# A change to a kernel

A Trainium2 kernel in raw Bass. Each change is traced through the code before it is run; then its result is given, and at the end why.

## The inputs

From the reference program:

~~~python
D_MODEL = 1024
BATCH = 1
SEQ = 512
DEPTH = 2
DEC_BATCH = 1
DEC_SEQ = 256
PAST_LEN = 128
N_MEM = 256
EPS = 1e-6
S5_WIDTH = D_MODEL // 2
S5_GROUP = 16
S5_GROUPS = S5_WIDTH // S5_GROUP
S5_STATE = 64
GLA_HEADS = 4
GLA_DV = (D_MODEL // 2) // GLA_HEADS
GLA_DK = GLA_DV // 2
GLA_RANK = 16
GLA_TAU = 16.0
GLA_CHUNK = 64
GLA_QK = GLA_HEADS * GLA_DK
GLA_V = GLA_HEADS * GLA_DV
EV_COLS = S5_WIDTH + 2 * GLA_QK + 2 * GLA_V + 2 * GLA_RANK
EV_SPLITS = (S5_WIDTH, S5_WIDTH + GLA_QK, S5_WIDTH + 2 * GLA_QK,
             S5_WIDTH + 2 * GLA_QK + GLA_V, S5_WIDTH + 2 * GLA_QK + 2 * GLA_V)
DIFF_HEADS = 8
DIFF_DK = 64
DIFF_DV = 2 * DIFF_DK
Q_BLOCK = 128
X_HEADS = 4
X_DH = D_MODEL // X_HEADS
D_FF = 4 * D_MODEL
N_EVEN = (DEPTH + 1) // 2
N_ODD = DEPTH // 2
kernel_name = "hybrid_s5_gla_diffattn_encoder"
~~~

The reference program's inputs, by name, type and shape:

~~~text
x_prompt: float32 [1, 512, 1024]
x_sample: float32 [1, 256, 1024]
mem_prompt: float32 [1, 256, 1024]
mem_sample: float32 [1, 256, 1024]
norm_mix: float32 [2, 1024]
norm_cross: float32 [2, 1024]
norm_mem: float32 [2, 1024]
norm_mlp: float32 [2, 1024]
ev_w_in: float32 [1, 1024, 2080]
ev_w_out: float32 [1, 1024, 1024]
s5_lambda_re: float32 [1, 2, 32, 64]
s5_lambda_im: float32 [1, 2, 32, 64]
s5_log_step: float32 [1, 2, 32]
s5_b_re: float32 [1, 2, 32, 64, 16]
s5_b_im: float32 [1, 2, 32, 64, 16]
s5_c_re: float32 [1, 2, 32, 16, 64]
s5_c_im: float32 [1, 2, 32, 16, 64]
s5_d: float32 [1, 32, 16]
s5_w_glu: float32 [1, 512, 512]
gla_w_gate: float32 [1, 2, 16, 256]
gla_b_gate: float32 [1, 2, 256]
gla_norm: float32 [1, 128]
od_w_in: float32 [1, 1024, 3072]
od_w_out: float32 [1, 1024, 1024]
diff_q_norm: float32 [1, 64]
diff_k_norm: float32 [1, 64]
diff_lambda_q1: float32 [1, 64]
diff_lambda_k1: float32 [1, 64]
diff_lambda_q2: float32 [1, 64]
diff_lambda_k2: float32 [1, 64]
diff_norm: float32 [1, 128]
x_w_q: float32 [2, 1024, 1024]
x_w_kv: float32 [2, 1024, 2048]
x_w_o: float32 [2, 1024, 1024]
x_q_norm: float32 [2, 256]
x_k_norm: float32 [2, 256]
mlp_w1: float32 [2, 1024, 4096]
mlp_w2: float32 [2, 4096, 1024]
~~~

## The kernel

This version passes the check below. Parts that the changes do not touch are left out, as marked.

~~~python
import math
from collections import deque
from contextlib import ExitStack
from itertools import zip_longest
import numpy as np
import concourse.bass as bass
from concourse import mybir
F32 = mybir.dt.float32
F32R = mybir.dt.float32r
U8 = mybir.dt.uint8
ALU = mybir.AluOpType
ACT = mybir.ActivationFunctionType
AX = mybir.AxisListType
P = 128
D = 1024
KT = D // P
TP, TS = 512, 256
T = TP + TS
TT = T // P
M = 512
# ... lines 21 to 25 left out
G, NS, GC = 32, 64, 16
SC = 8
NCH = T // SC
GB = 8
NB = G // GB
LAG = 2 * SC - 1
POS = SC + 2
GH, DK, DV, CH = 4, 64, 128, 64
NC12 = T // CH
# ... lines 35 to 62 left out
        self.sem = ctx.enter_context(nc.semaphore(name))
# ... lines 64 to 69 left out
class Chain:
    def __init__(self, sig):
        self.sig = sig
        self.n = 0
        self.eng = None
        self.reg = None
    def start(self, eng):
        self.eng, self.n = eng, 0
# ... lines 78 to 83 left out
    def __call__(self, ins):
        ins.then_inc(self.sig.sem, 1)
        if self.reg is None:
            self.n += 1
            self.eng.wait_ge(self.sig.sem, self.sig.base + self.n)
        else:
            self.in_loop += 1
            self.eng.wait_ge(self.sig.sem, self.reg * self.per + (self.sig.base + self.n + self.in_loop))
    def close(self):
        self.sig.base += self.n
        self.n = 0
def build(nc, params, x_in, mem_in, wt_in, wglu_in, wgate_in, bc_in, tab_in, u_dram, y_dram, k_dram, v_dram, qk_dram, vog_dram,
          lr_dram, out):
    ctx = ExitStack()
    with ctx:
        def sb(name, shape, dt=F32, on=ctx):
            return on.enter_context(nc.sbuf_tensor(name, shape, dt))
        def sig(name):
            return Signal(ctx, nc, name)
        par = sb("par", [P, NPAR])
        x = sb("x", [P, KT, T])
        gains = sb("gains", [P, 16])
        ps = ctx.enter_context(nc.psum_tensor("ps", [P, 8, 512], F32))
        def pcol(name, lo=0, n=None):
            a, w = COLS[name]
            return par[:, a + lo:a + lo + (w if n is None else n)]
        ident, ones, ones64 = pcol("ident"), pcol("ones"), pcol("ones64")
        def banks(b, n=T):
            return ps[:, b:b + 2, :].rearrange("p b n -> p (b n)")[:, 0:n]
        dchain = sig("dchain")
        achain = sig("achain")
        dve_chain, act_chain = Chain(dchain), Chain(achain)
        wl_tail = [sig(f"wl{i}") for i in range(NRAW)]
        yd, lr_parked = sig("yd"), sig("lr_parked")
        wh_tail, wr_tail, td_tail = sig("wh"), sig("wr"), sig("td")
        over = ExitStack()
        wlo = sb("wlo", [P, NRAW, KT, P], F32R, on=over)
        over.close()
        wraw = sb("wraw", [P, NRAW, KT, P])
        whi = sb("whi", [P, 4, KT, P], F32R)
        over = ExitStack()
        mix_h = sb("mix_h", [P, KT, T], F32R, on=over)
        mix_l = sb("mix_l", [P, KT, T], F32R, on=over)
        over.close()
        in_hP = sb("in_hP", [P, KT, TP], F32R)
        in_lP = sb("in_lP", [P, KT, TP], F32R)
        def mixer_in():
            NHI = 3
            NT = NT_MIX
            NAT = 4
            fs = ExitStack()
            in_h, in_l = mix_h, mix_l
            mem = sb("mix_mem", [P, KT, TP], on=fs)
            ymem = sb("mix_ymem", [P, TP], on=fs)
            lr = sb("lr", [32, T], on=fs)
            ub = sb("mix_u", [P, 4, T], on=fs)
            sm = sb("s5small", [P, 25, G], on=fs)
            names = ["step", "zr", "zi", "kk", "r", "rh", "sin", "sinh", "cos", "mag", "r8", "lbr", "lbi", "nr", "den", "cr",
                     "ci", "t0", "t1", "t2", "t3", "p2r", "p2i", "p4r", "p4i"]
            S = {n: sm[:, i, :] for i, n in enumerate(names)}
            fine = sb("s5fine", [P, 2, G, 17], on=fs)
            coarse = sb("s5coarse", [P, 2, 6, G], on=fs)
            bbar = sb("bbar", [P, 2, G, GC], on=fs)
            cc = sb("cc", [P, 2, G, GC], on=fs)
            qf = sb("qf", [P, 2, POS, G], on=fs)
            qr = sb("qr", [P, 2, SC, G], on=fs)
            tabs = sb("s5tabs", [P, 2 * (SC + 1) * G + 2 * G * GC], on=fs)
            pw = tabs[:, 0:2 * (SC + 1) * G].rearrange("p (i n g) -> p i n g", i=2, g=G)
            bin_ = tabs[:, 2 * (SC + 1) * G:].rearrange("p (i g c) -> p i g c", i=2, g=G)
            spare2 = [tabs[:, T * i:T * i + T] for i in range(2)]
            dd = sb("dd", [GC, G, GC], on=fs)
            chunkmask = sb("chunkmask", [P, NCH], on=fs)
            cl = sb("cl", [P, 2, GB, POS, GC], on=fs)
            vv = sb("vv", [P, 2, GB, P], on=fs)
            rot = [sb(n, [P, GB, NCH], on=fs) for n in ("rot_re", "rot_im")]
            sq3 = sb("sq3", [P, 3, T], on=fs)
            stage = sb("stage", [P, 3, T], on=fs)
# ... lines 161 to 171 stand in the diff
            tmpA = [spare2[0], vvf[:, 0, 0:T], vvf[:, 1, 0:T], spare2[1]]
            ysb, ge, yg = sq3[:, 0, :], sq3[:, 1, :], sq3[:, 2, :]
            pair = [sq3[:, 0, :], sq3[:, 1, :], sq3[:, 2, :], vvf[:, 0, 0:T]]
            y0 = sq3[:, 0, :]
            stf = stage[:, :, :].rearrange("p k t -> p (k t)")
            vsf = vst[:, :, :].rearrange("p k t -> p (k t)")
            square = [stage[:, 0, :], stage[:, 1, :], stage[:, 2, :], cl[:, 0].rearrange("p g n c -> p (g n c)")[:, 0:T]]
            early = [ubf[:, TP * i:TP * i + TP] for i in range(6)] + [vsf[:, TP * i:TP * i + TP] for i in range(2)]
            mbuf = [vst[:, 0, 0:TP], vst[:, 1, 0:TP], stage[:, 0, 0:TP], stage[:, 1, 0:TP]]
            par_l, bc_l = sig("m_par"), sig("m_bc")
            xl = [sig(f"m_x{i}") for i in range(4)]
            wl = [sig(f"m_w{i}") for i in range(NRAW)]
            wh, wr, td, tf = sig("m_wh"), sig("m_wr"), sig("m_td"), sig("m_tf")
            p_in, p_out = sig("m_pin"), sig("m_pout")
            zeros = sig("m_zeros")
            sqd, acd, ssum, sroot, an, ah, ar = (sig(f"m_{n}") for n in ("sqd", "acd", "ssum", "sroot", "an", "ah", "ar"))
            dec_ready = sig("m_dec")
            ud, t_v, vt_done, vt_ready, cl_ready, lag_done, rt_copied, rt_ready, m_loaded = (sig(f"m_{n}") for n in (
                "ud", "tv", "vtd", "vtr", "cl", "lag", "rtc", "rtr", "ml"))
            bu_done, st_ready, y_done, y_copied, y_e, y_e2, yg_ready = (sig(f"m_{n}") for n in (
                "bu", "st", "yd", "yc", "ye", "ye2", "ygr"))
            vtile, vcopied = sig("m_vt"), sig("m_vc")
            ul = [sig(f"m_ul{i}") for i in range(2)]
            meml, msq, msum, mroot, man, mah, mar = (sig(f"m_mem{n}") for n in ("l", "sq", "sum", "root", "an", "ah", "ar"))
            parked = [sig(f"m_park{i}") for i in range(3)]
            v_parked = [sig(f"m_vpark{i}") for i in range(2)]
            def is_v(n):
                return 8 <= n < 12
            parks = list(range(4, 16))
            def n_parked(s, n):
                return 16 * sum(1 for t in parks if t < n and t % 3 == s and not is_v(t))
            def g3(a):
                return a.rearrange("p (g j) -> p g j", j=NCH)
            def bc_g(a, n):
                return a.unsqueeze(2).to_broadcast([P, a.shape[1], n])
            def tt(o, a, b, op):
                dve_chain(nc.vector.tensor_tensor(o, a, b, op))
            def ts(o, a, s1, s2, op0, op1=None):
                dve_chain(nc.vector.tensor_scalar(o, a, s1, s2, op0, op1) if op1 is not None
                          else nc.vector.tensor_scalar(o, a, s1, s2, op0))
            def cmul(dr, di, ar_, ai, br, bi, t, conj=False, done=None):
                nc.vector.tensor_tensor(t[0], ar_, br, ALU.mult)
                nc.vector.tensor_tensor(t[1], ai, bi, ALU.mult)
                nc.vector.tensor_tensor(t[2], ar_, bi, ALU.mult)
                dve_chain(nc.vector.tensor_tensor(t[3], ai, br, ALU.mult))
                nc.vector.tensor_tensor(dr, t[0], t[1], ALU.add if conj else ALU.subtract)
                if conj:
                    last = nc.vector.tensor_tensor(di, t[3], t[2], ALU.subtract)
                else:
                    last = nc.vector.tensor_tensor(di, t[3], t[2], ALU.add)
                if done is None:
                    dve_chain(last)
                else:
                    last.then_inc(done.sem, 1)
            def load_weight(eng, n):
                eng.dma_start(wraw[:, n % NRAW, :, :], wt_in[WT["ev"] + n].rearrange("p (k n) -> p k n", k=KT)).then_inc(wl[n % NRAW].sem, 16)
            def load_next(eng, n):
                if n + NRAW < NT:
                    load_weight(eng, n + NRAW)
                else:
                    m = n + NRAW - NT
                    eng.dma_start(wraw[:, n % NRAW, :, :], wt_in[WT["kv0"] + KV_ORDER[m]].rearrange("p (k n) -> p k n", k=KT))\
                        .then_inc(wl_tail[n % NRAW].sem, 16)
            def load_u(sp, b):
                src = u_dram[P * b:P * b + P].rearrange("(g c) s j -> s c g j", c=GC)
                for s in range(SC):
                    sp.dma_start(u2[b % 2][GC * s:GC * s + GC], src[s]).then_inc(ul[b % 2].sem, 16)
            def load_mt(eng, b, lo=0, hi=SC):
                eng.wait_ge(rt_ready.sem, b + 1)
# ... lines 241 to 247 stand in the diff
                dst = y_dram[P * b:P * b + P].rearrange("(g c) t j -> t c g j", c=GC)
                for s in range(SC):
                    sp.dma_start(dst[s], g3(yg)[GC * s:GC * s + GC]).then_inc(yd.sem, 16)
            def park(sp, n):
                if n == NT - 1:
                    sp.wait_ge(tf.sem, 2 * NT)
                    sp.dma_start(lr_dram, lr[:, :]).then_inc(lr_parked.sem, 16)
                if n not in parks:
                    return
                if is_v(n):
                    sp.wait_ge(vcopied.sem, n - 7)
                    sp.dma_start(vog_dram[:, 0:4 * T].rearrange("p (j n) -> p j n", n=GH * DV)[:, :, (n - 8) * P:(n - 7) * P],
                                 vst[:, n % 2, :].rearrange("p (j n) -> p j n", n=P)).then_inc(v_parked[n % 2].sem, 16)
                else:
                    sp.wait_ge(tf.sem, 2 * n + 2)
                    dst = qk_dram[:, (n - 4) * T:(n - 3) * T] if n < 8 else vog_dram[:, (n - 8) * T:(n - 7) * T]
                    sp.dma_start(dst, stage[:, n % 3, :]).then_inc(parked[n % 3].sem, 16)
            def pe_tile(pe, n):
                if n < NAT:
                    pe.wait_ge(wl[n % NRAW].sem, 16 * (n // NRAW + 1))
                else:
                    pe.wait_ge(wr.sem, n - NAT + 1)
                if n == NAT:
                    pe.wait_ge(ar.sem, KT)
                m = 32 if n == NT - 1 else P
                for z, (lo, hi) in enumerate(((0, TP), (TP, T))):
                    if n >= 1:
                        pe.wait_ge(tf.sem, 2 * n - 1 + z)
                    for k in range(KT):
                        if n == 0 and z == 0:
                            pe.wait_ge(an.sem, k + 1)
                        if n < NAT:
                            last = nc.tensor.matmul(ps[:, z, 0:hi - lo], wraw[:, n % NRAW, k, :], x[:, k, lo:hi],
                                                    start=(k == 0), stop=(k == KT - 1))
                            continue
                        for j, (w_, x_) in enumerate(((whi[:, n % NHI], in_h), (whi[:, n % NHI], in_l), (wlo[:, n % NRAW], in_h))):
                            last = nc.tensor.matmul(ps[0:m, z, 0:hi - lo], w_[:, k, 0:m], x_[:, k, lo:hi],
                                                    start=(k == 0 and j == 0), stop=(k == KT - 1 and j == 2))
                    last.then_inc(td.sem, 1)
            def pe_zeros():
                w_, x_ = mix_h[:, 0, 0:P], mix_h[:, 1, 0:TP]
                w32, x32 = w_.bitcast(F32), x_.bitcast(F32)
                wide = mix_h[:, 0:2, 0:256]
                for i in range(5):
                    nc.tensor.matmul(ps[:, 7, :], w_, x_, start=(i == 0), stop=(i == 4))
                for i in range(6):
                    nc.tensor.matmul(ps[:, 6 + i % 2, :], w_, x_, start=True, stop=True)
                for i in range(5):
                    nc.tensor.matmul(ps[0:64, 7, :], w_[:, 0:64], x_, start=True, stop=True)
                for i in range(5):
                    nc.tensor.matmul(ps[0:32, 7, :], w_[:, 0:32], x_, start=True, stop=True)
                for i in range(5):
                    nc.tensor.matmul(ps[:, 7, :].rearrange("p (a b) -> p a b", a=2), w_, wide, start=True, stop=True)
                for i in range(6):
                    nc.tensor.matmul(ps[:, 6 + i % 2, 0:256], w_, x_[:, 0:256], start=True, stop=True)
                for i in range(2):
                    nc.tensor.matmul(ps[:, 7, :], w32, x32, start=True, stop=True)
            def pe_turn_v(pe, n):
                if not is_v(n):
                    return
                pe.wait_ge(tf.sem, 2 * n + 2)
                if n > 8:
                    pe.wait_ge(vcopied.sem, n - 8)
                for j in range(TT):
                    last = nc.tensor.transpose(banks(2)[:, j * P:(j + 1) * P], stage[:, n % 3, j * P:(j + 1) * P], ident)
                last.then_inc(vtile.sem, 1)
            def pe_vt(pe, b):
                pe.wait_ge(t_v.sem, b + 1)
                for i in range(2):
                    if i == 1 and b > 0:
                        pe.wait_ge(y_copied.sem, b)
                    for g in range(GB):
                        last = nc.tensor.transpose(banks(6 - 2 * i, 1024)[:, g * P:(g + 1) * P], vv[:, i, g, :], ident)
                    last.then_inc(vt_done.sem, 1)
            def pe_lag(pe, b):
                pe.wait_ge(cl_ready.sem, b + 1)
                pe.wait_ge(vt_ready.sem, 2 * b + 2)
                for g in range(GB):
                    for z in range(2):
                        rows = slice(NS * z, NS * z + NS)
                        lo = 0 if z == 0 else 2
                        for i in range(2):
                            last = nc.tensor.matmul(banks(4 + 2 * z, 1024)[0:GC, g * P:(g + 1) * P], bbar[rows, i, GB * b + g, :],
                                                    cl[rows, i, g, lo:lo + SC, :].rearrange("p n c -> p (n c)"),
                                                    start=(i == 0), stop=(i == 1))
                last.then_inc(lag_done.sem, 1)
            def pe_bu(pe, b):
                pe.wait_ge(ul[b % 2].sem, 16 * SC * (b // 2 + 1))
                if b == 0:
                    pe.wait_ge(rt_ready.sem, 1)
                else:
                    pe.wait_ge(vt_ready.sem, 2 * b + 2)
                for i in range(2):
                    for g in range(GB):
                        o = banks(4 + 2 * i, 1024)[:, g * P:g * P + NCH]
                        nc.tensor.matmul(o[0:NS], vT[:, i, g, 0:NS], u2[b % 2][:, g, :], start=True, stop=True)
                        last = nc.tensor.matmul(o[NS:P], vT[:, i, g, NS:P], u2[b % 2][:, g, ::-1], start=True, stop=True)
                last.then_inc(bu_done.sem, 1)
            def pe_y(pe, b):
                pe.wait_ge(m_loaded.sem, 16 * SC * (b + 1))
# ... lines 348 to 354 stand in the diff
                last.then_inc(y_done.sem, 1)
            def high(a, n):
                if n < NAT or n >= NT:
                    return
                a.wait_ge(wl[n % NRAW].sem, 16 * (n // NRAW + 1))
                if n >= NAT + NHI:
                    a.wait_ge(td.sem, 2 * (n - NHI + 1))
                nc.scalar.activation(whi[:, n % NHI, :, :], wraw[:, n % NRAW, :, :], ACT.Copy).then_inc(wh.sem, 1)
            def act_tile(a, n):
                high(a, n + NHI - 1)
                for z, (lo, hi) in enumerate(((0, TP), (TP, T))):
                    a.wait_ge(td.sem, 2 * n + 1 + z)
                    src = ps[:, z, 0:hi - lo]
                    if n < 4:
                        dst, src = (ub[:, n, :].rearrange("p (s j) -> p s j", s=SC)[:, :, lo // SC:hi // SC],
                                    src.rearrange("p (j s) -> p s j", s=SC))
                    elif n == NT - 1:
                        dst, src = lr[:, lo:hi], ps[0:32, z, 0:hi - lo]
                    else:
                        dst = stage[:, n % 3, lo:hi]
                        if z == 0 and n >= 7:
                            if is_v(n - 3):
                                a.wait_ge(vtile.sem, n - 10)
                            else:
                                a.wait_ge(parked[n % 3].sem, n_parked(n % 3, n))
                    nc.scalar.activation(dst, src, ACT.Copy, scale=float(DK ** -0.5) if n in (4, 5) else 1.0).then_inc(tf.sem, 1)
                load_next(a, n)
                if n == NT - 1:
                    for i in range(4):
                        a.dma_start(mem[:, 2 * i:2 * i + 2, :], mem_in[256 * i:256 * i + 256].rearrange("(k p) t -> p k t", p=P))\
                            .then_inc(xl[i].sem, 16)
            def act_v(a, n):
                if not is_v(n):
                    return
                a.wait_ge(vtile.sem, n - 7)
                if n >= 10:
                    a.wait_ge(v_parked[n % 2].sem, 16 * ((n - 8) // 2))
                nc.scalar.activation(vst[:, n % 2, :], banks(2), ACT.Copy).then_inc(vcopied.sem, 1)
            def act_vt(a, b):
                for i in range(2):
                    a.wait_ge(vt_done.sem, 2 * b + i + 1)
                    if b == 0 and i == 0:
                        a.wait_ge(ud.sem, 16 * 4)
                    nc.scalar.activation(vT[:, i, :, :].rearrange("p g c -> p (g c)"), banks(6 - 2 * i, 1024), ACT.Copy)\
                        .then_inc(vt_ready.sem, 1)
            def act_dec(a, b):
                for g in range(GB):
                    last = nc.scalar.activation(g3(dec)[:, g, :], chunkmask[:, :], ACT.Copy, scale=S["r8"][:, GB * b + g:GB * b + g + 1])
                last.then_inc(dec_ready.sem, 1)
            def high_tail(a, n):
                s_ = (NT + n) % NRAW
                a.wait_ge(wl_tail[s_].sem, 16)
                nc.scalar.activation(whi[:, (n + 3) % 4, :, :], wraw[:, s_, :, :], ACT.Copy).then_inc(wh_tail.sem, 1)
            def low_tail(v, n):
                s_ = (NT + n) % NRAW
                v.wait_ge(wh_tail.sem, n + 1)
                nc.vector.tensor_tensor(wlo[:, s_, :, :], wraw[:, s_, :, :], whi[:, (n + 3) % 4, :, :].bitcast(F32), ALU.subtract)\
                    .then_inc(wr_tail.sem, 1)
            def act_mem(a, k):
                a.wait_ge(man.sem, k + 1)
                nc.scalar.activation(in_hP[:, k, :], mbuf[k % len(mbuf)], ACT.Copy).then_inc(mah.sem, 1)
            lagf = banks(4, 1024)[0:GC].rearrange("c (g n d) -> c g n d", g=GB, n=SC)
            lagb = banks(6, 1024)[0:GC].rearrange("c (g n d) -> c g n d", g=GB, n=SC)
            def act_rt(a, b):
# ... lines 419 to 426 stand in the diff
                    a.wait_ge(yg_ready.sem, b)
                yp = banks(4, 1024).rearrange("p (g j) -> p g j", j=P)[:, :, 0:NCH]
                nc.scalar.activation(g3(ge), yp, ACT.Square, scale=math.sqrt(0.044715))
                nc.scalar.activation(g3(ysb), yp, ACT.Copy).then_inc(y_copied.sem, 1)
            def act_tanh(a, b):
                a.wait_ge(y_e.sem, b + 1)
                nc.scalar.activation(ge, ge, ACT.Tanh, scale=math.sqrt(2.0 / math.pi)).then_inc(y_e2.sem, 1)
            def low(v, n):
                if n >= NT:
                    return
                v.wait_ge(wh.sem, n - NAT + 1)
                nc.vector.tensor_tensor(wlo[:, n % NRAW, :, :], wraw[:, n % NRAW, :, :], whi[:, n % NHI, :, :].bitcast(F32), ALU.subtract)\
                    .then_inc(wr.sem, 1)
            def dve_vv(v, b):
                spare = stf if b == 0 else ubf
                tc = [spare[:, GB * P * i:GB * P * i + GB * P] for i in range(2)]
                for h in range(2):
                    hs = slice(GB * b + 4 * h, GB * b + 4 * h + 4)
                    bb = [bbar[:, i, hs, :].unsqueeze(2).to_broadcast([P, 4, SC, GC]) for i in range(2)]
                    qq = [qr[:, i, :, hs].rearrange("p n g -> p g n").unsqueeze(3).to_broadcast([P, 4, SC, GC]) for i in range(2)]
                    ta = [t_[:, 512 * j:512 * j + 4 * P].rearrange("p (g n c) -> p g n c", g=4, n=SC) for t_ in tc for j in range(2)]
                    o = [vv[:, i, 4 * h:4 * h + 4, :].rearrange("p g (n c) -> p g n c", n=SC) for i in range(2)]
                    cmul(o[0], o[1], bb[0], bb[1], qq[0], qq[1], ta, done=t_v if h else None)
            def dve_cl(v, b, halves=(0, 1)):
                spare = stf if b == 0 else tmpA[0]
                tmp = spare[:, 0:4 * POS * GC].rearrange("p (g n c) -> p g n c", g=4, n=POS)
                if b > 0:
                    v.wait_ge(y_done.sem, b)
                for h in halves:
                    hs = slice(GB * b + 4 * h, GB * b + 4 * h + 4)
                    cb = [cc[:, i, hs, :].unsqueeze(2).to_broadcast([P, 4, POS, GC]) for i in range(2)]
                    qb = [qf[:, i, :, hs].rearrange("p n g -> p g n").unsqueeze(3).to_broadcast([P, 4, POS, GC]) for i in range(2)]
                    o = [cl[:, i, 4 * h:4 * h + 4] for i in range(2)]
                    for i, op in ((0, ALU.add), (1, ALU.subtract)):
                        nc.vector.tensor_tensor(o[i], cb[0], qb[i], ALU.mult)
                        dve_chain(nc.vector.tensor_tensor(tmp, cb[1], qb[1 - i], ALU.mult))
                        last = nc.vector.tensor_tensor(o[i], o[i], tmp, op)
                        if h == 1 and i == 1:
                            last.then_inc(cl_ready.sem, 1)
                        else:
                            dve_chain(last)
            def dve_rot(v, b):
                gs = slice(GB * b, GB * b + GB)
                four = [t_.rearrange("p (g a c) -> p g a c", g=GB, c=16) for t_ in spare2]
                o = [t_[:, :, :].rearrange("p g (a c) -> p g a c", c=16) for t_ in rot]
                f = [fine[:, i, gs, 0:16].unsqueeze(2).to_broadcast([P, GB, 6, 16]) for i in range(2)]
                c = [coarse[:, i, :, gs].rearrange("p a g -> p g a").unsqueeze(3).to_broadcast([P, GB, 6, 16]) for i in range(2)]
                nc.vector.tensor_tensor(o[0], f[0], c[0], ALU.mult)
                nc.vector.tensor_tensor(four[0], f[1], c[1], ALU.mult)
                nc.vector.tensor_tensor(o[1], f[0], c[1], ALU.mult)
                dve_chain(nc.vector.tensor_tensor(four[1], f[1], c[0], ALU.mult))
                nc.vector.tensor_tensor(o[0], o[0], four[0], ALU.subtract)
# ... lines 479 to 486 stand in the diff
                bur = banks(4, 1024).rearrange("p (g j) -> p g j", j=P)[:, :, 0:NCH]
                bui = banks(6, 1024).rearrange("p (g j) -> p g j", j=P)[:, :, 0:NCH]
                er, ei = rot[0][:, :, :], rot[1][:, :, :]
                cmul(g3(z_[0]), g3(z_[1]), bur, bui, er, ei, [g3(t_) for t_ in tmpA], conj=True)
            def dve_scan(v, b):
                er, ei = rot[0][:, :, :], rot[1][:, :, :]
                v.wait_ge(dec_ready.sem, b + 1)
                for i in range(2):
                    ins = nc.vector.tensor_tensor_scan(out=z_[i], data0=dec, data1=z_[i], initial=0.0, op0=ALU.mult, op1=ALU.add)
                dve_chain(ins)
                nc.vector.tensor_tensor(g3(tmpA[0]), g3(z_[0]), er, ALU.mult)
                nc.vector.tensor_tensor(g3(tmpA[1]), g3(z_[1]), ei, ALU.mult)
                nc.vector.tensor_tensor(g3(tmpA[2]), g3(z_[0]), ei, ALU.mult)
                dve_chain(nc.vector.tensor_tensor(g3(tmpA[3]), g3(z_[1]), er, ALU.mult))
            def dve_states(v, b):
                for i, op in ((0, ALU.subtract), (1, ALU.add)):
                    o, a_, b_ = g3(z_[i]), g3(tmpA[2 * i]), g3(tmpA[2 * i + 1])
                    nc.vector.tensor_tensor(o[0:NS, :, 1:NCH], a_[0:NS, :, 0:NCH - 1], b_[0:NS, :, 0:NCH - 1], op)
                    dve_chain(nc.vector.tensor_tensor(o[NS:P, :, 0:NCH - 1], a_[NS:P, :, NCH - 2::-1], b_[NS:P, :, NCH - 2::-1], op))
                    nc.vector.memset(o[0:NS, :, 0:1], 0.0)
                    nc.vector.memset(o[NS:P, :, NCH - 1:NCH], 0.0)
                    nc.vector.memset(o[0:NS, :, TP // SC:TP // SC + 1], 0.0)
                    last = nc.vector.memset(o[NS:P, :, TP // SC - 1:TP // SC], 0.0)
                last.then_inc(st_ready.sem, 1)
            def dve_gelu(v, b):
                v.wait_ge(y_copied.sem, b + 1)
                nc.vector.scalar_tensor_tensor(ge, ge, 1.0, ysb, ALU.add, ALU.mult).then_inc(y_e.sem, 1)
            def dve_gelu_end(v, b):
                v.wait_ge(y_e2.sem, b + 1)
                if b > 0:
                    v.wait_ge(yd.sem, 16 * SC * b)
                nc.vector.scalar_tensor_tensor(yg, ge, 1.0, ysb, ALU.add, ALU.mult).then_inc(yg_ready.sem, 1)
            def dve_mem_root(v):
                bank, to = ps[:, 4, :], ymem[:, :]
                v.wait_ge(mroot.sem, 1)
                dve_chain(nc.vector.scalar_tensor_tensor(bank, bank, float(D * EPS), to, ALU.add, ALU.mult))
                dve_chain(nc.vector.scalar_tensor_tensor(bank, bank, -0.5 / D, to, ALU.mult, ALU.mult))
                dve_chain(nc.vector.scalar_tensor_tensor(to, bank, 1.5, to, ALU.add, ALU.mult))
            def dve_mem_apply(v, k):
                if k % 2 == 0:
                    v.wait_ge(xl[k // 2].sem, 32)
                if k in (2, 3):
                    v.wait_ge(parked[k - 2].sem, n_parked(k - 2, NT))
                if k >= len(mbuf):
                    v.wait_ge(mar.sem, k - len(mbuf) + 1)
                nc.vector.scalar_tensor_tensor(mbuf[k % len(mbuf)], mem[:, k, :], pcol("mem0", k, 1), ymem[:, :], ALU.mult, ALU.mult)\
                    .then_inc(man.sem, 1)
            def dve_mem_residue(v, k):
                v.wait_ge(mah.sem, k + 1)
                nc.vector.tensor_tensor(in_lP[:, k, :], mbuf[k % len(mbuf)], in_hP[:, k, :].bitcast(F32), ALU.subtract).then_inc(mar.sem, 1)
            TILES = [(6, 7), (8, 9, 10), (11, 12, 13), (14, 15, 16)]
            with nc.Block() as block:
                @block.sync
                def _(sp):
                    sp.dma_start(par[:, :], params).then_inc(par_l.sem, 16)
                    for i in range(4):
                        sp.dma_start(x[:, 2 * i:2 * i + 2, :], x_in[256 * i:256 * i + 256].rearrange("(k p) t -> p k t", p=P))\
                            .then_inc(xl[i].sem, 16)
                    sp.dma_start(ubf[:, 0:6 * TP].rearrange("p (k t) -> p k t", t=TP), mem_in[0:6 * P].rearrange("(k p) t -> p k t", p=P))\
                        .then_inc(meml.sem, 16)
                    sp.dma_start(vsf[:, 0:2 * TP].rearrange("p (k t) -> p k t", t=TP), mem_in[6 * P:8 * P].rearrange("(k p) t -> p k t", p=P))\
                        .then_inc(meml.sem, 16)
                    load_weight(sp, 0)
                    load_weight(sp, 1)
                    sp.dma_start(bin_[:, :, :, :], bc_in[0:2].rearrange("i p (g c) -> p i g c", c=GC)).then_inc(bc_l.sem, 16)
                    sp.dma_start(cc[:, :, :, :], bc_in[2:4].rearrange("i p (g c) -> p i g c", c=GC)).then_inc(bc_l.sem, 16)
                    lo = TAB["chunkmask"][0]
                    sp.dma_start(chunkmask[:, :], tab_in[:, lo:lo + NCH]).then_inc(bc_l.sem, 16)
                    for n in range(2, NRAW):
                        load_weight(sp, n)
                    for n in range(4):
                        sp.wait_ge(tf.sem, 2 * n + 2)
                        sp.dma_start(u_dram[P * n:P * n + P].rearrange("p s j -> p (s j)"), ub[:, n, :]).then_inc(ud.sem, 16)
# ... lines 560 to 587 left out
                def _(pe):
                    pe.wait_ge(zeros.sem, 1)
                    pe_zeros()
                    for i in range(4):
                        pe.wait_ge(acd.sem, i + 1)
                        nc.tensor.matmul(ps[:, 2, :], ones, pair[i][:, 0:512], start=(i == 0), stop=(i == 3))
                        last = nc.tensor.matmul(ps[:, 3, 0:TS], ones, pair[i][:, 512:T], start=(i == 0), stop=(i == 3))
# ... lines 595 to 632 left out
                def _(a):
# ... lines 634 to 659 left out
                    for k in range(KT):
                        a.wait_ge(an.sem, k + 1)
                        nc.scalar.activation(in_h[:, k, :], x[:, k, :], ACT.Copy).then_inc(ah.sem, 1)
# ... lines 663 to 702 left out
                def _(v):
# ... lines 704 to 709 left out
                    ts(S["kk"], S["zi"], 1.0 / (2 * math.pi), MAGIC, ALU.mult, ALU.add)
                    ts(S["kk"], S["kk"], -MAGIC, None, ALU.add)
                    dve_chain(nc.vector.scalar_tensor_tensor(S["r"], S["kk"], -TWO_PI_HI, S["zi"], ALU.mult, ALU.add))
                    dve_chain(nc.vector.scalar_tensor_tensor(S["r"], S["kk"], -TWO_PI_LO, S["r"], ALU.mult, ALU.add))
# ... lines 714 to 717 left out
                    ts(S["cos"], S["t0"], -2.0, 1.0, ALU.mult, ALU.add)
                    tt(S["lbr"], S["mag"], S["cos"], ALU.mult)
                    tt(S["lbi"], S["mag"], S["sin"], ALU.mult)
                    ts(S["nr"], S["lbr"], -1.0, None, ALU.add)
                    tt(S["t0"], pcol("lre"), pcol("lre"), ALU.mult)
                    tt(S["t1"], pcol("lim"), pcol("lim"), ALU.mult)
                    tt(S["den"], S["t0"], S["t1"], ALU.add)
# ... lines 725 to 728 left out
                    for i in range(4):
                        v.wait_ge(sqd.sem, 2 * i + 2)
                        nc.vector.tensor_tensor(pair[i], square[2 * i % 4], square[2 * i % 4 + 1], ALU.add).then_inc(acd.sem, 1)
# ... lines 732 to 745 left out
                    dve_chain(nc.vector.scalar_tensor_tensor(bank, bank, float(D * EPS), y0, ALU.add, ALU.mult))
                    dve_chain(nc.vector.scalar_tensor_tensor(bank, bank, -0.5 / D, y0, ALU.mult, ALU.mult))
                    dve_chain(nc.vector.scalar_tensor_tensor(y0, bank, 1.5, y0, ALU.add, ALU.mult))
# ... lines 749 to 761 left out
                    t3 = [sq3[:, 1 + i // 2, (i % 2) * 384:(i % 2) * 384 + 256].rearrange("p (g c) -> p g c", c=GC) for i in range(4)]
                    for h in range(2):
                        gs = slice(16 * h, 16 * h + 16)
                        cmul(bbar[:, 0, gs, :], bbar[:, 1, gs, :], bin_[:, 0, gs, :], bin_[:, 1, gs, :],
                             bc_g(S["cr"][:, gs], GC), bc_g(S["ci"][:, gs], GC), t3)
# ... lines 767 to 792 left out
                    dve_chain(nc.vector.tensor_tensor(dd[:, :, :], pcol("s5d")[0:GC].unsqueeze(2).to_broadcast([GC, G, GC]),
                                                      ident[0:GC, 0:GC].unsqueeze(1).to_broadcast([GC, G, GC]), ALU.mult))
# ... lines 795 to 837 left out
        def trunk_tail(mem, ymem):
# ... lines 839 to 855 left out
            in_h = {"P": in_hP, "S": sb("in_hS", [P, KT, TS], F32R, on=fl)}
            in_l = {"P": in_lP, "S": sb("in_lS", [P, KT, TS], F32R, on=fl)}
# ... lines 858 to 878 left out
            xf = x[:, :, :].rearrange("p k t -> p (k t)")
            yin = x[:, 0:4, :]
            qk = {"P": part("P", 4608, 4, TP), "S": xf[:, 3072:4096].rearrange("p (k n) -> p k n", k=4)}
            vtok = {"P": part("P", 6656, BL["P"], GH * DV), "S": xf[:, 4096:5120].rearrange("p (j n) -> p j n", j=BL["S"])}
            og = {"P": part("P", 6656, GH, TP), "S": xf[:, 4096:5120].rearrange("p (k n) -> p k n", k=GH)}
            scT = [xf[:, 5120:6144].rearrange("p (z n) -> p z n", z=2), scT2]
            gset = {"A": R["S"][:, 0:3072], "B": xf[:, 0:3072]}
# ... lines 886 to 892 left out
            lr = dist[0:32, 0:T]
# ... lines 894 to 1239 left out
            def load_kv(eng, g, layer):
                for i in range(2):
                    eng.wait_ge(kout[i].sem, (layer + 1) * 32 * XH // 2)
                    eng.wait_ge(vout[i].sem, (layer + 1) * 32 * KT // 2)
                eng.dma_start(km[g], k_dram[layer, GI[g]].rearrange("p (k m) -> p k m", k=KT)).then_inc(gs[g]["kvl"].sem, 16)
                eng.dma_start(vm[g], v_dram[layer, GI[g]].rearrange("p (j d) -> p j d", j=2)).then_inc(gs[g]["kvl"].sem, 16)
            def high(a, n):
# ... lines 1247 to 1249 left out
                nc.scalar.activation(whi[:, (n + 3) % NHI, :, :], wraw[:, ws(n), :, :], ACT.Copy).then_inc(wh.sem, 1)
# ... lines 1251 to 1419 left out
            def act_tile(a, t):
# ... lines 1421 to 1427 left out
                elif prod.kind == "mem":
                    h, j = i % KT // 2, i % 2
                    a.wait_ge(td.sem, m + 1)
                    if i < KT:
# ... lines 1432 to 1436 left out
                        nc.scalar.activation(ktmp[:, h % 2, j, :], acc_ps, ACT.Copy).then_inc(tf[b].sem, 1)
                    else:
# ... lines 1439 to 1442 left out
                        nc.scalar.activation(ring[g][:, j, :], acc_ps, ACT.Copy).then_inc(tf[b].sem, 1)
                elif prod.kind == "q":
# ... lines 1445 to 1448 left out
                    nc.scalar.activation(qx[g][:, i, :], acc_ps, ACT.Copy).then_inc(tf[b].sem, 1)
                elif prod.kind == "qkv":
# ... lines 1451 to 1455 left out
                    if i < 16:
                        nc.scalar.activation(ring[g][:, i % 2, :], acc_ps, ACT.Square).then_inc(z["sqd"].sem, 1)
                        dst = (dq, dk)[i // 8][g][:, i % 8, :]
                        nc.scalar.activation(dst, acc_ps, ACT.Copy).then_inc(tf[b].sem, 1)
                    else:
                        nc.scalar.activation(ring[g][:, i % 2, :], acc_ps, ACT.Copy).then_inc(tf[b].sem, 1)
                elif prod.kind == "up":
# ... lines 1463 to 1465 left out
                    nc.scalar.activation(hid_h[g][:, i, :], acc_ps, ACT.Copy).then_inc(z["hx"].sem, 1)
# ... lines 1467 to 1472 left out
            def act_fin(a, nm, lo, hi):
# ... lines 1474 to 1476 left out
                for k in range(lo, hi):
                    a.wait_ge(z["an"].sem, nm.an + k + 1)
                    nc.scalar.activation(in_h[nm.g][:, k, :], ring[nm.g][:, k % 2, :], ACT.Copy).then_inc(z["ah"].sem, 1)
# ... lines 1480 to 1495 left out
            def act_cross_copy(a, c_, t):
                if 0 <= t - 1 < c_.n:
# ... lines 1498 to 1501 left out
                    nc.scalar.activation(at[:, q_ % 2, :], ps[:, 5 + q_ % 2, :], ACT.Copy).then_inc(trc.sem, 1)
# ... lines 1503 to 1510 left out
            def act_diff_copy(a, d_, t):
                g, z = d_.g, gs[d_.g]
                if 0 <= t - 2 < d_.n:
# ... lines 1514 to 1517 left out
                    nc.scalar.activation(at[:, q_ % 2, 0:N[g]], ps[:, 5, 0:N[g]], ACT.Copy).then_inc(trc.sem, 1)
# ... lines 1519 to 1524 left out
                if d_.last(t - 5):
                    h = (t - 5) // BL[g]
                    a.wait_ge(z["an"].sem, d_.an + h + 1)
                    nc.scalar.activation(in_h[g][:, h, :], ring[g][:, 1, :], ACT.Copy).then_inc(z["ah"].sem, 1)
            def dve_stat(v, s):
                z, bank, to = gs[s.g], ps[:, s.bank, s.lo:s.lo + s.n], s.to[:, 0:s.n]
                v.wait_ge(z["sroot"].sem, s.root)
                dve_chain(nc.vector.scalar_tensor_tensor(bank, bank, float(s.width * EPS), to, ALU.add, ALU.mult))
                dve_chain(nc.vector.scalar_tensor_tensor(bank, bank, -0.5 / s.width, to, ALU.mult, ALU.mult))
                nc.vector.scalar_tensor_tensor(to, bank, 1.5, to, ALU.add, ALU.mult).then_inc(z["snew"].sem, 1)
                v.wait_ge(z["snew"].sem, s.new)
            def dve_sum(v, nm, i):
# ... lines 1537 to 1542 left out
                nc.vector.tensor_tensor(acc[g][:, :], ring[g][:, 0, :] if i == 1 else acc[g][:, :], ring[g][:, i % 2, :], ALU.add)\
                    .then_inc(z["acd"].sem, 1)
            def dve_tile(v, t):
                prod, i, m = t
                g, z, b = prod.g, gs[prod.g], m % 2
                if prod.kind == "res":
# ... lines 1549 to 1551 left out
                    nc.vector.tensor_tensor(x[:, i, cols(g)], ps[:, b, 0:N[g]], x[:, i, cols(g)], ALU.add).then_inc(tf[b].sem, 1)
# ... lines 1553 to 1556 left out
                elif prod.kind == "mem" and i < KT and i % 2 == 1:
                    v.wait_ge(z["sqd"].sem, prod.sq + i + 1)
                    nc.vector.tensor_tensor(ring[g][:, 1, :], ring[g][:, 0, :], ring[g][:, 1, :], ALU.add).then_inc(z["kad"].sem, 1)
# ... lines 1560 to 1563 left out
            def dve_post(v, t):
# ... lines 1565 to 1581 left out
                if prod.kind == "q" and i % 2 == 1:
                    v.wait_ge(z["sqd"].sem, prod.sq + i + 1)
                    nc.vector.tensor_tensor(ring[g][:, 1, :], ring[g][:, 0, :], ring[g][:, 1, :], ALU.add).then_inc(z["qad"].sem, 1)
# ... lines 1585 to 1637 left out
            def dve_diff_prob(v, d_, t):
                g, z = d_.g, gs[d_.g]
                if 0 <= t - 1 < d_.n:
# ... lines 1641 to 1650 left out
                    nc.vector.scalar_tensor_tensor(vtmp[:, q_ % 2, 0:N[g]], e_[:, 1, :], s_[:, 7:8], e_[:, 0, :], ALU.mult, ALU.add)\
# ... lines 1652 to 1699 left out
            def act_glu(a, o, k):
# ... lines 1701 to 1708 left out
                nc.scalar.activation(e_[:, TP:T], ps[:, b + 1, 0:TS], ACT.Exp, scale=-0.5).then_inc(glx.sem, 1)
# ... lines 1710 to 1795 left out
            def act_gla(a, u, k):
# ... lines 1797 to 1803 left out
                        nc.scalar.activation(u.krel[z], u.krel[z], ACT.Ln, bias=pcol("one")).then_inc(eout.sem, 1)
                elif k == 3:
                    if i > 0:
                        a.wait_ge(kvd.sem, i)
                    for z in range(2):
                        a.wait_ge(ktd.sem, 2 * i + z + 1)
                        nc.scalar.activation(koT[:, z, 0:u.n], ps[:, 5 + z, 0:u.n], ACT.Copy).then_inc(ktr.sem, 1)
                elif k == 6:
                    a.wait_ge(ood.sem, i + 1)
                    for hh in range(2):
                        last = nc.scalar.activation(qk[u.g][:, 2 * hh + u.t, :], o_ps(hh)[:, 0:u.n], ACT.Copy)
# ... lines 1815 to 1834 left out
            def dve_gla(v, u, k):
                i, C = u.i, u.C
                if k == 1:
                    if i == 3:
                        v.wait_ge(ood.sem, 2)
                    for z in range(2):
                        v.wait_ge(zd.sem, 2 * i + z + 1)
                        col = COLS["bgate"][0] + 2 * z + u.t
                        ins = nc.vector.tensor_scalar(u.gate[z], ps[:, 3 + z, 0:u.n], par[:, col:col + 1], None, ALU.add)
# ... lines 1844 to 1858 left out
                elif k == 5:
# ... lines 1860 to 1866 left out
                    for j in range(1, C - 1):
                        for z in range(2):
                            c, nx = runs[z][j - 1], runs[z][j]
                            ins = nc.vector.scalar_tensor_tensor(state_[:, z, nx, :], state_[:, z, c, :], ga[:, i % 2, z, c:c + 1], kv_ps(z, nx),
                                                                 ALU.mult, ALU.add)
# ... lines 1872 to 1876 left out
            def dve_gla_post(v, u, k):
# ... lines 1878 to 1884 left out
                for z in range(2):
                    o = slice(None, None, 1 if z == 0 else -1)
                    ins = nc.vector.tensor_tensor_scan(out=u.qrel[z][:, o], data0=gm[:, 0:u.n], data1=u.gate[z][:, o], initial=0.0,
                                                       op0=ALU.mult, op1=ALU.add)
# ... lines 1889 to 1894 left out
                for z in range(2):
# ... lines 1896 to 1898 left out
                    nc.vector.tensor_tensor(to, to, cum[:, 1 - z:C - z, ref], ALU.add)
# ... lines 1900 to 1932 left out
            def act_split(a, gl_, lo, hi):
                z = gs[gl_.g]
                for k in range(lo, hi):
# ... lines 1936 to 1941 left out
                    nc.scalar.activation(in_h[gl_.g][:, k, :], gl_.src(k), ACT.Copy).then_inc(z["ah"].sem, 1)
# ... lines 1943 to 1948 left out
            def load_gates(a, g, n):
                a.wait_ge(ood.sem, n)
                a.dma_start(og[g], vog_dram[:, 4 * T:8 * T].rearrange("p (h t) -> p h t", h=GH)[:, :, cols(g)]).then_inc(ogl[g].sem, 16)
# ... lines 1952 to 1960 left out
            with nc.Block() as block:
                @block.sync
                def _(sp):
# ... lines 1964 to 1968 left out
                    def load_qkv(g):
                        sp.dma_start(qk[g], qk_dram.rearrange("p (k t) -> p k t", k=4)[:, :, cols(g)]).then_inc(qkl[g].sem, 16)
                        sp.dma_start(vtok[g], vog_dram[:, 0:4 * T].rearrange("p (j n) -> p j n", n=GH * DV)
# ... lines 1972 to 2064 left out
                                    a.wait_ge(gs["P"]["ar"].sem, gl["P"].ar + KT)
# ... lines 2066 to 2070 left out
                def _(v):
# ... lines 2072 to 2080 left out
                    for n_, (t, steps) in enumerate(slots):
                        if n_ == 2:
                            v.wait_ge(lam_a.sem, 3)
                            dve_chain(nc.vector.tensor_tensor(lam[:, 4:5], lam[:, 3:4], lam[:, 2:3], ALU.subtract))
                            dve_chain(nc.vector.tensor_scalar(lam[:, 5:6], lam[:, 4:5], -LAMBDA_INIT, None, ALU.add))
# ... lines 2086 to 2132 left out
def kernel(**inputs):
# ... lines 2134 to 2138 left out
    def cols(v):
        return v.reshape(-1, P).T
# ... lines 2141 to 2158 left out
    put("s5d", w["s5_d"][0].T)
# ... lines 2160 to 2168 left out
    b_ri = [w[n][0].transpose(0, 2, 1, 3).reshape(P, G * GC) for n in ("s5_b_re", "s5_b_im")]
    c_ri = [w[n][0].transpose(0, 3, 1, 2).reshape(P, G * GC) for n in ("s5_c_re", "s5_c_im")]
# ... lines 2171 to 2190 left out
    arrays = {
        "params": par,
        "x_in": _np.concatenate([w["x_prompt"][0], w["x_sample"][0]], 0).T,
        "mem_in": _np.concatenate([w["mem_prompt"][0], w["mem_sample"][0]], 0).T,
# ... lines 2195 to 2205 left out
    scratch += [nc.dram_tensor(n, (P, w_ * T), F32, kind="Internal").ap() for n, w_ in (("qk_scratch", 4), ("vog_scratch", 8))]
    scratch.append(nc.dram_tensor("lr_scratch", (32, T), F32, kind="Internal").ap())
    out = nc.dram_tensor("y_out", (D, T), F32, kind="ExternalOutput").ap()
    build(nc, *args, *scratch, out)
    r = _run(nc, [arrays], core_ids=[0])
    y = r.results[0]["y_out"].T
    return (y[None, :TP], y[None, TP:])
~~~

## The check

Each version is built for the chip and then run in the instruction-level simulator with its race detector on. The run must end, and the outputs must be finite and agree with the reference within bounds. A version can fail by a data race, a semaphore race, a deadlock, NaN or inf, wrong values, a read of memory that it has not written, or a refusal by the build. The simulator fills memory that was never written with NaN and refuses most reads of bytes that still belong to an earlier tile.

## Change 1, to the kernel above

~~~diff
--- before.py
+++ after.py
@@ -161,11 +161,12 @@
             vst = sb("vst", [P, 2, T], on=fs)
             ubf = ub[:, :, :].rearrange("p k t -> p (k t)")
             vT = ubf[:, 0:2 * GB * P].rearrange("p (i g c) -> p i g c", i=2, g=GB)
-            mt = ubf[:, 2 * GB * P:3 * GB * P].rearrange("p (g c) -> p g c", g=GB)
+            mt = ubf[:, 2 * GB * P:3 * GB * P].rearrange("p (n g) -> p n g", g=GB)
             xf = x[:, :, :].rearrange("p k t -> p (k t)")
             dec = x[:, 1, :]
             z_ = [x[:, 2, :], x[:, 3, :]]
-            rt = xf[0:GC, 4 * T:4 * T + GB * LAG * GC].rearrange("p (g n c) -> p g n c", g=GB, n=LAG)
+            rt = xf[0:GC, 4 * T:4 * T + GB * LAG * GC].rearrange("p (n c g) -> p n c g", g=GB, n=LAG)
+            rt_g = rt.rearrange("p n c g -> p g n c")
             free_words = xf[:, 4 * T + GB * LAG * GC:8 * T]
             u2 = [w.rearrange("p (g j) -> p g j", j=NCH) for w in (x[:, 0, :], free_words[:, 0:T])]
             vvf = vv[:, :, :, :].rearrange("p i g c -> p i (g c)")
@@ -241,7 +242,7 @@
                 if b > 0:
                     eng.wait_ge(y_done.sem, b)
                 for s in range(lo, hi):
-                    eng.dma_start(mt[GC * s:GC * s + GC, :, :], rt[:, :, SC - 1 - s:2 * SC - 1 - s, :].rearrange("c g t d -> c g (t d)"))\
+                    eng.dma_start(mt[GC * s:GC * s + GC, :, :], rt[:, SC - 1 - s:2 * SC - 1 - s, :, :].rearrange("c t d g -> c (t d) g"))\
                         .then_inc(m_loaded.sem, 16)
             def store_y(sp, b):
                 sp.wait_ge(yg_ready.sem, b + 1)
@@ -348,7 +349,7 @@
                 pe.wait_ge(st_ready.sem, b + 1)
                 for g in range(GB):
                     o = banks(4, 1024)[:, g * P:g * P + NCH]
-                    nc.tensor.matmul(o, mt[:, g, :], u2[b % 2][:, g, :], start=True, stop=False)
+                    nc.tensor.matmul(o, mt[:, :, g], u2[b % 2][:, g, :], start=True, stop=False)
                     for i in range(2):
                         last = nc.tensor.matmul(o, cl[:, i, g, 1:SC + 1, :].rearrange("p n c -> p (n c)"),
                                                 g3(z_[i])[:, g, :], start=False, stop=(i == 1))
@@ -419,8 +420,8 @@
                 a.wait_ge(lag_done.sem, b + 1)
                 if b > 0:
                     a.wait_ge(m_loaded.sem, 16 * SC * b)
-                nc.scalar.activation(rt[:, :, SC:LAG, :], lagf[:, :, 1:SC, :], ACT.Copy)
-                nc.scalar.activation(rt[:, :, 0:SC, :], lagb, ACT.Copy).then_inc(rt_copied.sem, 1)
+                nc.scalar.activation(rt_g[:, :, SC:LAG, :], lagf[:, :, 1:SC, :], ACT.Copy)
+                nc.scalar.activation(rt_g[:, :, 0:SC, :], lagb, ACT.Copy).then_inc(rt_copied.sem, 1)
             def act_y(a, b):
                 a.wait_ge(y_done.sem, b + 1)
                 if b > 0:
@@ -479,8 +480,8 @@
                 dve_chain(nc.vector.tensor_tensor(o[1], o[1], four[1], ALU.add))
             def dve_rt(v, b):
                 v.wait_ge(rt_copied.sem, b + 1)
-                dve_chain(nc.vector.tensor_tensor(rt[:, :, SC - 1, :], rt[:, :, SC - 1, :], lagf[:, :, 0, :], ALU.add))
-                nc.vector.tensor_tensor(rt[:, :, SC - 1, :], rt[:, :, SC - 1, :], dd[:, GB * b:GB * b + GB, :], ALU.add)\
+                dve_chain(nc.vector.tensor_tensor(rt_g[:, :, SC - 1, :], rt_g[:, :, SC - 1, :], lagf[:, :, 0, :], ALU.add))
+                nc.vector.tensor_tensor(rt_g[:, :, SC - 1, :], rt_g[:, :, SC - 1, :], dd[:, GB * b:GB * b + GB, :], ALU.add)\
                     .then_inc(rt_ready.sem, 1)
             def dve_input(v, b):
                 v.wait_ge(bu_done.sem, b + 1)
~~~

### Trace

1. The hunks in order.
 - Hunk 1: `mt` changes from `(g c)` to `(n g)` over the same `ubf` words. `rt` changes from `(g n c)` to `(n c g)` over the same `xf` words. A new permuted view `rt_g` appears.
 - Hunk 2: in `load_mt`, the source becomes `rt[:, SC-1-s:2*SC-1-s, :, :]` flattened to `c (t d) g`, into `mt[GC*s:GC*s+GC, :, :]`. The increment on `m_loaded` is kept.
 - Hunk 3: in `pe_y`, the stationary operand becomes `mt[:, :, g]`.
 - Hunk 4: in `act_rt`, two PSUM-to-SBUF copies write through `rt_g`.
 - Hunk 5: in `dve_rt`, two adds on row `SC - 1` go through `rt_g`.

 No semaphore, wait, bank or allocation is altered.

2. Hunk 1, shapes. `ubf` holds 4*768 = 3072 words. `mt` takes words 2*8*128 = 2048 to 3072, which is 1024 words. With g=8 the rearrange gives n = 128, so `mt` is [128, 128, 8] with strides 8 and 1. `rt` takes 4T = 3072 to 3072 + 8*15*16 = 4992 of `xf` on partitions 0..15. With g=8 and n=15, c = 1920/120 = 16, so the shape is [16, 15, 16, 8] with strides 128, 8, 1. `rt_g` is [16, 8, 15, 16] with strides 1, 128, 8. It is a pure permutation, the same kind as `qr[...].rearrange("p n g -> p g n")`. `free_words` still starts at 4T + 1920. Can a neighbour now be overlapped? `u2[1]` is `free_words[:, 0:T]`, beginning just past the last `rt` word 4991. `vT` ends at word 2048 of `ubf`, where `mt` begins. The extents are unchanged.

3. Hunk 4, the ACT writes. `nc.scalar.activation(rt_g[:, :, SC:LAG, :], lagf[:, :, 1:SC, :], ACT.Copy)`: the output is [16, 8, 7, 16] and the input, from `lagf` as `c (g n d)`, is [16, 8, 7, 16]. Element (g, n, d) goes to offset n*128 + d*8 + g for n = 8..14. First trip, g=0 n=8 d=0: word 1024. Last, g=7 n=14 d=15: 1792 + 120 + 7 = 1919. The second copy takes n = 0..7 from `lagb`, words 0 to 1023. Together they fill all 1920 words once, and each (g, n, d) matches the old logical index.

 Is the access pattern legal? The SBUF page of the Trainium skill says the partition comes from dim 0 and later dims step along it, in a 4-D tensor layout. Here there are the partition dim and three free dims. Moreover n stride 128 = 16*8, so n and d fold to one stride of 8. All elements are fp32 on 4-byte addresses, the partition start is 0, and the source is PSUM, which ScalarE may read. Nothing is refused.

4. Ordering of the ACT writes against earlier readers. `act_rt` keeps `a.wait_ge(m_loaded.sem, 16 * SC * b)` for b > 0. At b=1 that is 128, all eight DMAs of trip 0 fully landed; at b=3 it is 384. Can trip b's own DMAs fill that count? They wait for `rt_ready >= b + 1`, which comes only after this `act_rt`, so the 128 are exactly those of earlier trips. The write after read is ordered for any layout of the region.

 The two copies carry only one increment, on the second. Their word ranges, 1024..1919 and 0..1023, are disjoint. The PSUM page states that the ScalarE queue is strict FIFO, so the increment belongs to the later of the two. The new layout places the row DVE modifies, words 896..1023, wholly inside the range of the copy that carries the increment.

5. Hunk 5. `v.wait_ge(rt_copied.sem, b + 1)` precedes the first add. `rt_g[:, :, 7, :]` is [16, 8, 16] with strides 1 and 8. `lagf[:, :, 0, :]` is [16, 8, 16] with strides 128 and 1. `dd[:, 8b:8b+8, :]` is [16, 8, 16]. The shapes agree. The in-place output has the identical pattern to its input, so no element is read after being overwritten by another position.

 The second add reads what the first wrote; `dve_chain` around the first increments `dchain` and waits on it, which supplies the semaphore that the VectorE page demands for a same-engine read-after-write. The first add has one PSUM input. The second has two SBUF inputs, `rt_g` and `dd`, both starting at partition 0, so the different-quadrant hang condition does not arise. Is d on the right axis? `dd[c, g, d]` is diagonal in c and d, and in `rt_g` the partition is c and the last axis is d. This is the same meaning as before.

6. Hunk 2, the DMA. For s=0 the slice is n = 7..14, words 896..1919; for s=3 it is n = 4..11, words 512..1535; for s=7 it is n = 0..7, words 0..1023. Each is [16, 8, 16, 8]. Merging t and d needs stride_t = 16*stride_d: 128 = 16*8, so `(t d)` is 128 steps of 8, followed by g at step 1. The source is [16, 128, 8]. The destination `mt[16s:16s+16, :, :]` is [16, 128, 8] with strides 8 and 1. The shapes match element for element; both are a contiguous 1024-word run on each partition.

 Does either side step partitions in a later dim or run off its row? The DMA page warns of both. Partitions are dim 0 only, and the last word, 1919, is inside the region. Both sides begin with 16 partitions, so 16 engines can share it, and the increment stays 16. Descriptor counts are tiny against 65,535.

 Waits: `rt_ready >= b + 1`, and for b > 0 `y_done >= b`, before rewriting `mt`. Does `rt_ready` also cover the n = 8..14 rows ACT wrote? They were issued ahead of the copy whose increment DVE awaits, and ScalarE is FIFO; this chain is unaltered.

7. First use of the `mt` words at b=0. They are `ub` rows holding late `ub` tiles, parked to `u_dram`. `act_vt` waits `ud >= 64` before its first write; `pe_lag` needs `vt_ready >= 2`, and `act_rt` needs `lag_done`. So `load_mt(0)` comes after the four stores of `ub`. In later trips `dve_vv` uses `ubf` words 0..2047 as scratch, short of `mt`. The row order within `mt` does not matter to either.

8. Hunk 3. `pe.wait_ge(m_loaded.sem, 16 * SC * (b + 1))` gives 128 at b=0, 256 at b=1 and 512 at b=3, all DMAs so far. `mt[:, :, g]` is [128, 128] with column step 8 words (32 bytes). g=0 reads offsets 0, 8, ..., 1016; g=4 reads 4..1020; g=7 reads 7..1023. All were written, since eight DMAs of 16 partitions cover 128.

 Is a strided fp32 stationary operand legal? The TensorE page limits the column step only for fast weight load, which excludes fp32, and a step of 8 is far inside the 16-bit step field. Contiguity matters there for speed, and the 8-byte cacheline warning concerns PSUM, whose output `o` is untouched.

 Value: stationary[(s c), (t d)] = rt[c, 7 - s + t, d, g], contracted with `u2[b % 2][:, g, :]` whose partitions are (s, c). This is the old product. The following `cl` matmuls accumulate with the same column order (t, d) and the same start/stop flags.

9. Stale names: every printed use of `mt` and `rt` is in the hunks. The verdict assumes that the unprinted engine schedules call these helpers, as the unchanged signatures permit.

10. Weighing: the layout is changed consistently at producer, modifier, copier and consumer, with identical extents and waits. The riskiest new access is the strided `mt[:, :, g]`, closed by the matching destination `mt[GC * s:GC * s + GC, :, :]` and the `m_loaded` wait. The next riskiest is the flattening `c (t d) g`, closed by 128 = 16*8. The forecast is a pass, the residue being an unseen build rule on strided weights.

Verdict before the run: it passes the check (chance of passing: 94 in 100).

### Result

The version passed the check. It also gave the right result on a Trainium2 chip.

## Why change 1 passed

A near version was refused by the build:

~~~text
AssertionError: matmul: the stationary operand (lhsT) lowers to [[3072, 128], [128, 8], [1, 16]], which must be a [K, M] pattern with exactly one free dimension (got 3 dims including the partition dim); slice or rearrange lhsT so its free dims merge (the compiler back end: "RHS AP can only have one free dimension")
  line 2133, in build: trunk_tail(*mixer_in())
  line 588, in mixer_in: @block.tensor
  line 615, in _: pe_y(pe, 0)
  line 352, in pe_y: nc.tensor.matmul(o, mt[:, :, g, :], u2[b % 2][:, g, :], start=True, stop=False)
~~~

From that version to this one (the hunks that bear on the fault; one other is left out):

~~~diff
--- before.py
+++ after.py
@@ -162,10 +162,10 @@
             ubf = ub[:, :, :].rearrange("p k t -> p (k t)")
             vT = ubf[:, 0:2 * GB * P].rearrange("p (i g c) -> p i g c", i=2, g=GB)
-            mt = ubf[:, 2 * GB * P:3 * GB * P].rearrange("p (t g d) -> p t g d", t=SC, g=GB)
+            mt = ubf[:, 2 * GB * P:3 * GB * P].rearrange("p (n g) -> p n g", g=GB)
             xf = x[:, :, :].rearrange("p k t -> p (k t)")
             dec = x[:, 1, :]
             z_ = [x[:, 2, :], x[:, 3, :]]
-            rt = xf[0:GC, 4 * T:4 * T + GB * LAG * GC].rearrange("p (n g c) -> p n g c", g=GB, n=LAG)
-            rt_g = rt.rearrange("p n g c -> p g n c")
+            rt = xf[0:GC, 4 * T:4 * T + GB * LAG * GC].rearrange("p (n c g) -> p n c g", g=GB, n=LAG)
+            rt_g = rt.rearrange("p n c g -> p g n c")
             free_words = xf[:, 4 * T + GB * LAG * GC:8 * T]
             u2 = [w.rearrange("p (g j) -> p g j", j=NCH) for w in (x[:, 0, :], free_words[:, 0:T])]
@@ -243,5 +243,5 @@
                     eng.wait_ge(y_done.sem, b)
                 for s in range(lo, hi):
-                    eng.dma_start(mt[GC * s:GC * s + GC], rt[:, SC - 1 - s:2 * SC - 1 - s, :, :])\
+                    eng.dma_start(mt[GC * s:GC * s + GC, :, :], rt[:, SC - 1 - s:2 * SC - 1 - s, :, :].rearrange("c t d g -> c (t d) g"))\
                         .then_inc(m_loaded.sem, 16)
             def store_y(sp, b):
@@ -350,5 +350,5 @@
                 for g in range(GB):
                     o = banks(4, 1024)[:, g * P:g * P + NCH]
-                    nc.tensor.matmul(o, mt[:, :, g, :], u2[b % 2][:, g, :], start=True, stop=False)
+                    nc.tensor.matmul(o, mt[:, :, g], u2[b % 2][:, g, :], start=True, stop=False)
                     for i in range(2):
                         last = nc.tensor.matmul(o, cl[:, i, g, 1:SC + 1, :].rearrange("p n c -> p (n c)"),
~~~

The place most likely to break is the stationary operand of the matmul in `pe_y`. The message gives the rule: `lhsT` must lower to a [K, M] pattern with exactly one free dimension.

The near version viewed the block as `p (t g d) -> p t g d` and passed `mt[:, :, g, :]`. Its pattern `[[3072, 128], [128, 8], [1, 16]]` has free steps 128 and 1. They could merge only if 128 equalled 16 * 1, so three dims remained and the build refused it at that matmul.

This version views the block as `p (n g) -> p n g` with `g` innermost and passes `mt[:, :, g]`. Its free part is one dimension, 128 elements at step 8, so the operand is [128, 128]. The old `mt[:, g, :]` met the rule with 128 elements at step 1.

The values stay right because the producer moved too. `rt` is `(n c g)`, and `load_mt` flattens `c t d g -> c (t d) g`, which is exact since 128 = 16 * 8. Column n of `mt` is therefore t * 16 + d, the order in which the `cl` matmuls accumulate into the same `o`.

The trace in hindsight. Step 8 decided it: `mt[:, :, g]` is "[128, 128] with column step 8 words", one free dimension, which the message's rule requires. The step did not name that rule; it weighed the step size instead, and step 10 kept "an unseen build rule on strided weights" as the open doubt. The near run shows that the rule counts free dimensions. The pass settles that a step of 8 words is accepted by the build, and the chip run gave the right result with it.

The recounted numbers hold: 1024 words of `mt`, 1920 of `rt`, and waits of 128, 256 and 512.

Step 9 rests on left-out engine schedules; the run bears out its assumption for this version.

To carry over. When a change moves the layout of a matmul's stationary operand, write its lowered steps and counts and check that the free dims merge into one, then check that the DMA filling it uses the same column order.
